# A change to a kernel

A Trainium2 kernel in raw Bass. Each change is traced through the code before it is run; then its result is given, and at the end why.

## The inputs

From the reference program:

~~~python
D_MODEL = 2048
BATCH = 1
SEQ = 512
DEPTH = 2
DEC_BATCH = 8
DEC_SEQ = 16
PAST_LEN = 128
CHUNK = 64
N_A_LAYERS = DEPTH // 2
N_B_LAYERS = DEPTH - N_A_LAYERS
MIX_WIDTH = (3 * D_MODEL) // 4
MEM_WIDTH = D_MODEL // 4
MEM_HEADS = 4
MEM_HEAD_DIM = MEM_WIDTH // MEM_HEADS
N_MEM = 256
SSM_GROUP = 16
SSM_GROUPS = MIX_WIDTH // SSM_GROUP
SSM_STATE = 64
SB_HEAD_DIM = 128
SB_HEADS = MIX_WIDTH // SB_HEAD_DIM
SB_BLOCK = 128
IN_WIDTH = 2 * MIX_WIDTH + 2 * MEM_WIDTH
OUT_WIDTH = MIX_WIDTH + MEM_WIDTH
EPS = 1e-6
DT_MIN = 1e-3
DT_MAX = 1e-1
kernel_name = 'yoco_s5_stickbreaking_stream_step'
~~~

The reference program's inputs, by name, type and shape:

~~~text
x_prompt: float32 [1, 512, 2048]
x_sample: float32 [8, 16, 2048]
cache_k: float32 [8, 128, 12, 128]
cache_v: float32 [8, 128, 12, 128]
cache_mem_k: float32 [2, 8, 256, 4, 128]
cache_mem_v: float32 [2, 8, 256, 4, 128]
state_ssm: float32 [1, 8, 96, 64, 2]
mem_prompt: float32 [1, 256, 2048]
w_in_a: float32 [1, 2048, 4096]
w_out_a: float32 [1, 2048, 2048]
g_pre_a: float32 [1, 2048]
g_post_a: float32 [1, 2048]
ssm_lam_re: float32 [1, 96, 64]
ssm_lam_im: float32 [1, 96, 64]
ssm_log_dt: float32 [1, 96]
ssm_b_re: float32 [1, 96, 64, 16]
ssm_b_im: float32 [1, 96, 64, 16]
ssm_c_re: float32 [1, 96, 16, 64]
ssm_c_im: float32 [1, 96, 16, 64]
ssm_d: float32 [1, 96, 16]
w_glu: float32 [1, 1536, 1536]
b_glu: float32 [1, 1536]
g_kv: float32 [2048]
w_kv: float32 [2048, 3072]
w_in_b: float32 [1, 2048, 4096]
w_out_b: float32 [1, 2048, 2048]
g_pre_b: float32 [1, 2048]
g_post_b: float32 [1, 2048]
w_mem_k: float32 [2, 2048, 512]
w_mem_v: float32 [2, 2048, 512]
~~~

## The kernel

This version passes the check below. Parts that the changes do not touch are left out, as marked.

~~~python
from contextlib import ExitStack
import math
import concourse.bass as bass
from concourse import mybir
F32 = mybir.dt.float32
F32R = mybir.dt.float32r
I32 = mybir.dt.int32
ALU = mybir.AluOpType
ACT = mybir.ActivationFunctionType
AX = mybir.AxisListType
ds = bass.ds
P = 128
D = 2048
KT = D // P
SEQ, NB, DSEQ = 512, 8, 16
NT = SEQ // P + 1
TOK = NT * P
HALF = TOK // 2
# ... lines 19 to 24 left out
SCALE = 1.0 / math.sqrt(P)
G, ST, GH = 96, 64, 16
PAIRS = G // 2
STEPS = 8
NC = TOK // STEPS
PC = SEQ // STEPS
JB = 8
BATCHES = PAIRS // JB
# ... lines 33 to 44 left out
class Order:
    def __init__(self, eng, sem):
        self.eng, self.sem, self.n, self.start = eng, sem, 0, None
# ... lines 48 to 51 left out
    def count(self):
        return self.n if self.start is None else self.start[1] * self.start[2] + self.n
    def wait(self):
        self.eng.wait_ge(self.sem, self.count())
    def enter(self, i, per):
        self.start = (self.n, i, per)
    def leave(self, times):
        base, i, per = self.start
        assert self.n - base == per, (self.n - base, per)
        self.n = base + per * times
        self.start = None
def build(nc, io, out, scr):
    with ExitStack() as ctx:
        def sb(name, shape, dt=F32):
            return ctx.enter_context(nc.sbuf_tensor(name, shape, dt))
        def sem(name):
            return ctx.enter_context(nc.semaphore(name))
        ctx.enter_context(nc.allow_non_contiguous_dma(reason="small tables and states"))
        XH, XL = sb("XH", [P, KT, TOK], F32R), sb("XL", [P, KT, TOK], F32R)
        WH = sb("WH", [P, RING, 1024], F32R)
# ... lines 72 to 78 stand in the diff
        FN = 22688
        FA = sb("FA", [P, FN])
        PS = ctx.enter_context(nc.psum_tensor("PS", [P, 8, 512], F32))
        def place(shapes, at=0):
            views = []
            for shape in shapes:
                n = int(math.prod(shape))
                v = FA[:, at:at + n]
                names = "abcde"[:len(shape)]
                if len(shape) > 1:
                    v = v.rearrange("p (" + " ".join(names) + ") -> p " + " ".join(names),
                                    **{names[k]: shape[k] for k in range(len(shape))})
                views.append(v)
                at += n
            assert at <= FN, at
            return views
# ... lines 95 to 98 left out
        phases = {}
        at = 0
        for name, w, kts, cw, gcol, chunks, upc in (
                ("mem", None, 2, RW, None, 4, 8),
                ("in_a", io["w_in_a"][0], 4, CW, 0, 16, 4),
                ("glu", io["w_glu"][0], 3, CW, None, 6, 4),
                ("out_a", io["w_out_a"][0], 2, RW, None, 4, 8),
                ("kv", io["w_kv"], 2, RW, 16, 6, 8),
# ... lines 107 to 113 left out
        for ph in phases.values():
# ... lines 115 to 119 left out
        def load_unit(eng, ph, U, k, src):
# ... lines 121 to 123 left out
            eng.dma_start(wview(RAW, slot, ph), src).then_inc(s_ld[slot], 16)
        def split_high(eng, ph, U, k):
            slot = k % RING
            eng.wait_ge(s_ld[slot], (U - slot) * (16 // RING) + 16)
            if ph.gcol is None:
                n = ph.kts * ph.cw
                eng.activation(WH[:, slot, 0:n], RAW[:, slot, 0:n], ACT.Copy).then_inc(s_wh, 1)
            else:
                for kt in range(ph.kts):
                    g = ph.gcol + (k % ph.upc) * ph.kts + kt
                    ins = eng.activation(wview(WH, slot, ph)[:, kt, :], wview(RAW, slot, ph)[:, kt, :], ACT.Copy,
                                         scale=vec[:, g:g + 1])
                ins.then_inc(s_wh, 1)
        def split_low(eng, ph, U, k):
# ... lines 138 to 140 left out
            if ph.gcol is None:
                eng.tensor_tensor(WL[:, slot, 0:n], RAW[:, slot, 0:n], WH[:, slot, 0:n].bitcast(F32),
                                  ALU.subtract).then_inc(s_wl, 1)
# ... lines 144 to 151 left out
        def ahead(split, eng, ph, U, k):
            if isinstance(U, int):
                if U + LEAD < UNITS:
                    nph, nk = TABLE[U + LEAD]
                    split(eng, nph, U + LEAD, nk)
            else:
                split(eng, ph, U + LEAD, (k + LEAD) % ph.upc)
# ... lines 159 to 174 left out
        s_st = {n: [sem(f"stage_stored_{n}{k}") for k in range(2)] for n in ("mem", "in_a", "in_b")}
        s_par, s_parT, s_parE = sem("params_loaded"), sem("params_turned"), sem("params_copied")
        s_zero = sem("zeros_set")
# ... lines 178 to 289 left out
        def complex_product(eng, mine, dst, a, b, t, ready=None):
# ... lines 291 to 322 left out
        def ssm_pool(pool, i):
            pool.wait_ge(s_cT, i + 1)
            pool.wait_ge(s_memset, 1)
            for q in range(2):
                for j, name in enumerate(("ssm_c_re", "ssm_c_im")):
                    src = io[name][0].rearrange("(x j q) h p -> x q j h p", q=2, j=JB)[ds(i, 1), q].rearrange("o j h p -> (o j) h p")
                    pool.dma_start(CR[:, j, q * ST:q * ST + ST], src).then_inc(s_crd, 16)
            src = io["state_ssm"][0].rearrange("b (x j q) p r -> x b j (q p r)", q=2, j=JB)[ds(i, 1)].rearrange("o b j f -> (o b) j f")
            pool.dma_start(SR[0:64, :], src).then_inc(s_crd, 16)
            loop_wait(pool, s_bv, i + 1)
            for j, name in enumerate(("ssm_b_re", "ssm_b_im")):
                src = io[name][0].rearrange("(x j q) p h -> x (q p) j h", q=2, j=JB)[ds(i, 1)].rearrange("o m j h -> (o m) j h")
                pool.dma_start(BR[:, j, :, :], src).then_inc(s_brd, 16)
        def ssm_small(pool, i):
            def load_u():
# ... lines 338 to 340 left out
                src = scr["in_a"][ds(i * 2, 2)].rearrange("m (g h) (s c) -> s h (m g) c", h=GH, s=STEPS)
                for s in range(STEPS):
                    pool.dma_start(U[s * GH:s * GH + GH, :, :], src[s]).then_inc(s_u, 16)
            def spread_lags():
# ... lines 345 to 347 left out
                src = scr["lags"].rearrange("(x g) h m -> x h g m", g=2 * JB)[ds(i, 1)].rearrange("o h g m -> (o h) g m")
# ... lines 349 to 467 left out
        def ssm_act(act, mine, i):
# ... lines 469 to 475 left out
            def second():
# ... lines 477 to 506 left out
        def ssm_dve(dve, mine, i):
            tt = dve.tensor_tensor
            def level(lv):
# ... lines 510 to 522 left out
                for k in range(2):
                    new = W[:, k, :, s:PC]
# ... lines 525 to 538 left out
            def second():
# ... lines 540 to 544 left out
            def fourth():
# ... lines 546 to 549 left out
                for step in range(2):
# ... lines 551 to 559 left out
                    for k in range(2):
                        new = sample[:, k, :, :, step]
# ... lines 562 to 565 left out
                for q in range(2):
                    r = slice(q * ST, q * ST + ST)
                    dve.tensor_copy(HPZ[r, :, q, :, 1:PC], W[r, :, :, 0:PC - 1])
                    new = HPZ[r, :, q, :, PC:NC].rearrange("p r j (b k) -> p r j b k", k=2)
# ... lines 570 to 592 left out
        MQ, AM = place([(MH, TOK), (MIXB, TOK)], at=FN - KT * TOK)
# ... lines 594 to 606 left out
        SLOT = {(k, b): sl for k, b, sl in ROWS}
# ... lines 608 to 624 left out
        def mem_pe(pe, l, place_):
            for kind, t in [(k, t) for q, k, t in MEM_STEPS if q == place_]:
                if kind in "KP":
# ... lines 628 to 632 left out
                    if kind == "K":
                        layer_wait(pe, l, f"rows{SLOT['K', t]}", 16 * NTH["K", t])
                        src = MROWS[:, SLOT["K", t]]
# ... lines 636 to 698 left out
        def mem_queries_dve(dve, l):
# ... lines 700 to 708 left out
            for a in range(2):
                src = MQ[:, :, SEQ:TOK].rearrange("p h (m a i) -> p h m a i", a=2, i=DSEQ)[:, :, :, a, :]
# ... lines 711 to 719 left out
        def mem_act(act, l, unit):
            def exps(t):
# ... lines 722 to 726 left out
                for h in range(MH):
                    ins = act.activation(MPR[:, h, :], PS[:, 4 + h // 2, (h % 2) * NM:(h % 2 + 1) * NM], ACT.Exp,
                                         bias=sm[:, t % 2, 1, h:h + 1], scale=SCALE, accum_out=sm[:, t % 2, 2, h:h + 1])
# ... lines 730 to 758 left out
        def mem_dve(dve, mine, l, unit):
# ... lines 760 to 782 left out
            for kind, t in [(k, t) for q, k, t in MEM_STEPS if q // 4 == unit]:
# ... lines 784 to 789 left out
                elif kind == "P":
                    if t:
                        layer_wait(dve, l, "values", min(t, NT - 1))
# ... lines 793 to 809 left out
                elif kind == "A":
                    layer_wait(dve, l, "values", t + 1)
# ... lines 812 to 827 left out
        def mem_pool(pool, l, then):
            pool.memset(QZ[:], 0.0).then_inc(mm["zeros"], 1)
            for n, (kind, b, slot) in enumerate(ROWS):
                if n == 1:
                    pool.dma_start(QRAW if l == 0 else MQ[:], scr[SRC[l]][2 * MIXB:2 * MIXB + MH].rearrange("k p n -> p k n")).then_inc(mm["q_loaded"], 16)
                    pool.dma_start(MS[:], scr[SRC[l]][2 * MIXB + MH:NBLK].rearrange("k p n -> p k n")).then_inc(mm["g_loaded"], 16)
# ... lines 834 to 838 left out
                for k, x, _ in last:
                    if (k, x) in TURN:
                        layer_wait(pool, l, "turned", TURN[k, x] + 1)
                    elif k == "s":
                        layer_wait(pool, l, "scores", NT)
                    elif x < 0:
                        layer_wait(pool, l, "values", NT - 1)
                    else:
                        layer_wait(pool, l, "value_stream", x + 1)
                if kind == "K":
                    src = out["mem_k_prompt"][l, 0] if b == 0 else io["cache_mem_k"][l, b - 1]
                else:
                    src = out["mem_v_prompt"][l, 0] if b < 0 else io["cache_mem_v"][l, b]
                if (kind, b) == ("V", 0):
                    pool.memset(PTZ[:], 0.0).then_inc(mm["zeros"], 1)
                pool.dma_start(MROWS[:, slot], src.rearrange("(t p) h d -> p t (h d)", p=P)).then_inc(mm[f"rows{slot}"], 16)
# ... lines 855 to 858 left out
        SG, GT, GS = place([(2, TOK), (2, TOK), (2, TOK)])
        GB1, = place([(TOK,)], at=FN - KT * TOK - TOK)
        F_Y, F_A, F_B = 0, MIXB, MIXB + KT
        ORDER_A = list(range(MIXB, KT)) + list(range(MIXB))
        GATE_BLOCKS = [0, 1, 8, 9, 10, 11]
# ... lines 864 to 871 left out
        def fill_high(act, first, k):
            xh, xl, e = fill_views(first, k)
            act.activation(xh, e, ACT.Copy).then_inc(s_fh, 1)
        def fill_low(dve, first, n, k):
            xh, xl, e = fill_views(first, k)
            dve.wait_ge(s_fh, first + n + 1)
            dve.tensor_tensor(xl, e, xh.bitcast(F32), ALU.subtract).then_inc(s_fl, 1)
        s_osq = [sem(f"out_squared{l}") for l in range(2)]
        s_osum, s_x1, s_x1st = sem("out_summed"), sem("residual_ready"), sem("x1_stored")
# ... lines 881 to 894 stand in the diff
        def sb_pe(pe, i, r):
            h = i * 2 + r
            def turn():
                pe.wait_ge(s_kr, h * 48 + 48)
                pe.wait_ge(s_oe, h * 3 + 2)
                for x in range(4):
                    for j in range(4 * x, min(4 * x + 4, 13)):
                        ins = pe.transpose(PS[:, 4 + x, (j % 4) * P:(j % 4 + 1) * P], KR[:, j, :], ident[:])
                    if x == 3:
                        pe.wait_ge(s_zero, 4)
                        ins = pe.transpose(PS[:, 7, P:2 * P], OST[:], ident[:])
# ... lines 906 to 936 stand in the diff
                pe.matmul(PS[:, 7, P:], VR[:, 1, :], WT[:, 1, 0:3 * P], start=False, stop=False, **kw)
                pe.matmul(PS[:, 7, 2 * P:], VR[:, 2, :], WT[:, 2, 0:2 * P], start=False, stop=False, **kw)
                pe.matmul(PS[:, 7, 3 * P:], VR[:, 3, :], WT[:, 2, 2 * P:3 * P], start=False, stop=True, **kw).then_inc(s_o, 1)
                pe.matmul(PS[:, 4, 0:P], WT[:, 1, 3 * P:], VR[:, 4, :], start=True, stop=False, **kw)
                for a in range(2):
                    for m in range(4):
# ... lines 943 to 959 stand in the diff
                    pool.dma_start(dst[:, 0:4, :], a).then_inc(s, 16)
                    a = out[f"{name}_sample"].rearrange("b i h d -> h (b i) d")[ds(h, 1)].rearrange("o p d -> (o p) d")
# ... lines 962 to 1013 stand in the diff
                act.activation(OS[:, 0:SEQ], PS[:, 7, :], ACT.Copy).then_inc(s_oe, 1)
                act.wait_ge(s_o, h * 2 + 4)
# ... lines 1016 to 1037 stand in the diff
        def _(sp):
            def src_wide(w, k, kts, c0, cw):
                return w.rearrange("(k p) n -> p k n", p=P)[:, k * kts:(k + 1) * kts, c0:c0 + cw] if isinstance(c0, int) \
                    else w.rearrange("(k p) n -> p k n", p=P)[:, k * kts:(k + 1) * kts, ds(c0, cw)]
            ph = phases["mem"]
            for U in range(4 * ph.upc):
                if U < 4:
                    c = slice(U * RW, U * RW + RW)
# ... lines 1046 to 1050 left out
            def chunk(ph, n, col):
                for k in range(ph.upc):
                    load_unit(sp, ph, ph.first + ph.upc * n + k, k, src_wide(ph.w, k, ph.kts, col, ph.cw))
            def projections(ph):
                chunk(ph, 0, 0)
                with sp.Fori(0, BATCHES) as i:
                    chunk(ph, 2 * i + 1, i * CW + CW)
                    chunk(ph, 2 * i + 2, i * CW + 10 * CW)
                for n in range(13, 16):
                    chunk(ph, n, (n - 6) * CW)
# ... lines 1061 to 1079 left out
        def unit_stationary(pe, ph, U, k, n, between=None):
            pe.wait_ge(s_wl, U + 1)
            pe.wait_ge(s_wh, U + 1)
            wh, wl = wview(WH, k % RING, ph), wview(WL, k % RING, ph)
            for q in range(4):
                m, h = q // 2, q % 2
                if between:
                    between(q)
                if k == 0 and not (isinstance(n, int) and n == 0):
                    pe.wait_ge(s_ev[ph.name], 4 * n - 3 + q)
                for kt in range(ph.kts):
                    last = k == ph.upc - 1 and kt == ph.kts - 1
                    x = (slice(None), k * ph.kts + kt, slice(h * HALF, h * HALF + HALF))
                    w = (slice(None), kt, slice(m * P, m * P + P))
                    ins = three(pe, PS[:, q, 0:HALF], wh[w], wl[w], XH[x], XL[x], k == 0 and kt == 0, last)
                if q == 3:
                    ins.then_inc(s_wu, 1)
                elif k == ph.upc - 1:
                    ins.then_inc(s_bank[ph.name], 1)
        def unit_moving(pe, ph, U, k, n, tiles, fill=None, bank=0, sets=1, ready=None):
# ... lines 1100 to 1189 left out
        def _(pe):
# ... lines 1191 to 1222 left out
            def chunk(ph, n):
                for k in range(ph.upc):
                    unit_stationary(pe, ph, ph.upc * n + ph.first + k, k, n)
# ... lines 1226 to 1228 left out
            def chunks_with_memory(ph, l):
                for n in range(13, 16):
                    for k in range(ph.upc):
                        at = ((n - 13) * 3 + k) * 4
                        if l == 1 and at == 4:
                            pe.wait_ge(s_oe, 39)
# ... lines 1235 to 1282 left out
            turn_x1(pe, 3)
            row_chunks(phases["kv"], ready=x1_ready)
            pe.wait_ge(s_ev["kv"], 30)
            ph = phases["in_b"]
# ... lines 1287 to 1298 stand in the diff
            chunks_with_memory(ph, 1)
            pe.wait_ge(s_ev["in_b"], 64)
            row_chunks(phases["out_b"], (F_B, ORDER_B), last=1)
            last_chunk(phases["out_b"])
        @block.scalar
        def _(act):
            mine = Order(act, s_act)
            def store_memory(n, t):
                if n:
                    act.wait_ge(s_st["mem"][t], 16 * n)
# ... lines 1309 to 1311 left out
                act.dma_start(dst[P * t:P * t + P, :], EST[:, t, 0:RW]).then_inc(s_st["mem"][t], 16)
# ... lines 1313 to 1317 left out
            split_high(act, ph, 0, 0)
            memory_quarter(1)
            split_high(act, ph, 1, 1)
            for U in range(ph.first, ph.first + 4 * ph.upc):
# ... lines 1322 to 1324 left out
                if U == 3:
                    act.wait_ge(s_parT, 1)
                    act.activation(vec[:, 0:60], PS[:, 7, 0:60], ACT.Copy).then_inc(s_vec, 1)
# ... lines 1328 to 1347 left out
            def store_blocks(name, n, col, q):
                m, h = q // 2, q % 2
                ph = phases[name]
                if h == 0:
                    if not (isinstance(n, int) and n == 0):
                        act.wait_ge(s_st[name][m], n * 16)
                bank_full(act, ph, n, q, 4)
                act.activation(EST[:, m, h * HALF:h * HALF + HALF], PS[:, q, 0:HALF], ACT.Copy).then_inc(s_ev[name], 1)
                if h == 1:
                    act.wait_ge(s_ev[name], n * 4 + q + 1)
                    dst = scr[name][ds(col * 2 + m, 1)].rearrange("o p n -> (o p) n") if not isinstance(col, int) \
                        else scr[name][col * 2 + m]
                    act.dma_start(dst, EST[:, m, :]).then_inc(s_st[name][m], 16)
            def chunk(name, n, col, aux=()):
                ph = phases[name]
                for k in range(ph.upc):
                    ahead(split_high, act, ph, ph.upc * n + ph.first + k, k)
                    if k < len(aux) and aux[k]:
                        aux[k]()
                for q in range(4):
                    store_blocks(name, n, col, q)
            for t in range(2):
                act.wait_ge(s_st["mem"][t], 64)
# ... lines 1371 to 1377 left out
            for n in range(13, 16):
                for k in range(ph.upc):
# ... lines 1380 to 1389 left out
                    if n == 15 and k:
                        act.wait_ge(s_wu, U)
                        for kb in range(4 * k - 4, 4 * k):
                            act.wait_ge(s_gel, kb + 1)
# ... lines 1394 to 1397 left out
            for n in range(ph.chunks):
                for k in range(ph.upc):
# ... lines 1400 to 1405 left out
                    if n == ph.chunks - 1 and k:
                        act.wait_ge(s_wu, ph.upc * n + ph.first + k)
                        for kb in range(3 * k - 3, 3 * k):
                            act.wait_ge(s_gm, kb + 1)
                            fill_high(act, F_A, kb)
                    if k < 2:
                        kb = 2 * n + k
                        act.wait_ge(s_gt[k], 16 * (n + 1))
                        if kb >= 2:
                            act.wait_ge(s_gm, kb - 1)
                        act.activation(GS[:, k, :], GT[:, k, :], ACT.Sigmoid).then_inc(s_gs, 1)
                for q in range(4):
# ... lines 1418 to 1421 left out
                    act.activation(SG[:, m, h * HALF:h * HALF + HALF], PS[:, q, 0:HALF], ACT.Sigmoid,
                                   bias=vec[:, 48 + 2 * n + m:49 + 2 * n + m]).then_inc(s_ev["glu"], 1)
            for kb in range(9, MIXB):
                act.wait_ge(s_gm, kb + 1)
# ... lines 1426 to 1464 left out
            def kv_chunk(n, name, col):
                for k in range(ph.upc):
                    ahead(split_high, act, ph, ph.upc * n + ph.first + k, k)
                for t in range(NT):
# ... lines 1469 to 1471 left out
                    act.activation(KV_STAGE[:, t, :], PS[:, t, :], ACT.Copy).then_inc(s_ev["kv"], 1)
                for t in range(NT):
# ... lines 1474 to 1476 left out
                    act.dma_start(dst[:, ds(col, RW)], KV_STAGE[:, t, :]).then_inc(s_kvst[t], 16)
            kv_chunk(0, "k", 0)
            with act.Fori(1, 3) as i:
                kv_chunk(i, "k", i * RW)
            with act.Fori(3, 5) as i:
# ... lines 1482 to 1495 stand in the diff
            act.wait_ge(s_kt, 53)
            act.wait_ge(s_oss, 208)
            act.activation(OS[:, SEQ:TOK], PS[:, 7, P:2 * P], ACT.Copy).then_inc(s_oe, 1)
            act.wait_ge(s_oe, 39)
            act.dma_start(sample_out(BATCHES * 2, 1)[0], OS[:, SEQ:TOK]).then_inc(s_oss, 16)
            for m in range(2):
                act.wait_ge(s_st["in_b"][m], 208)
            for n in range(13, 16):
                for k in range(ph.upc):
                    U = ph.upc * n + ph.first + k
                    ahead(split_high, act, ph, U, k)
# ... lines 1507 to 1538 left out
        def _(dve):
# ... lines 1540 to 1565 left out
            def chunk(ph, n, aux=()):
                for k in range(ph.upc):
                    ahead(split_low, dve, ph, ph.upc * n + ph.first + k, k)
                    if k < len(aux) and aux[k]:
                        aux[k]()
# ... lines 1571 to 1592 left out
            for n in range(ph.chunks):
# ... lines 1594 to 1601 left out
                for m in range(2):
                    kb = 2 * n + m
                    dve.wait_ge(s_gs, kb + 1)
                    mine(dve.tensor_tensor(GS[:, m, :], GS[:, m, :], GT[:, m, :], ALU.mult))
                    mine.wait()
                    mine(dve.tensor_tensor(AM[:, kb, :], AM[:, kb, :], GS[:, m, :], ALU.mult))
                    mine.wait()
                    dve.wait_ge(s_ev["glu"], 4 * n + 2 * m + 2)
                    dve.tensor_tensor(AM[:, kb, :], AM[:, kb, :], SG[:, m, :], ALU.mult).then_inc(s_gm, 1)
            for kb in range(9, MIXB):
                fill_low(dve, F_A, 4 + kb, kb)
            def out_row(l, n, t):
# ... lines 1614 to 1617 left out
                if n == ph.chunks - 1:
                    k = NT + 2 * NT * l + t
                    dve.tensor_reduce(ss[:, k:k + 1], ss4[:, l, t:t + 1, :], AX.X, ALU.add).then_inc(s_osum, 1)
# ... lines 1621 to 1630 left out
            def residual(l, t):
# ... lines 1632 to 1636 left out
                dve.scalar_tensor_tensor(out=OUTROW[:, t, :], in0=OUTROW[:, t, :], scalar=rstd[:, k:k + 1], in1=RES[slot],
                                         op0=ALU.mult, op1=ALU.add).then_inc(s_x1, 1)
            def diagonal(t):
# ... lines 1640 to 1642 left out
                dve.tensor_scalar(DIAGS[:, t % 2, :], ident[:], rstd[:, 10 + t:11 + t], None, ALU.mult).then_inc(s_dg, 1)
# ... lines 1644 to 1667 left out
            turned_low(dve, 11)
            ph = phases["kv"]
            with dve.Fori(0, 5) as i:
                chunk(ph, i)
            chunk(ph, 5)
# ... lines 1673 to 1681 stand in the diff
                    ahead(split_low, dve, ph, ph.upc * n + ph.first + k, k)
                    if n == 13 and k == 0:
                        mem_queries_dve(dve, 1)
                    if k < 3:
                        mem_dve(dve, mine, 1, (n - 13) * 3 + k)
# ... lines 1687 to 1692 left out
                        if 0 <= j < 6:
                            kb = GATE_BLOCKS[j]
                            dve.wait_ge(s_gb_ld, 16 * (j + 1))
                            dve.tensor_tensor(AM[:, kb, :], AM[:, kb, :], GB1[:], ALU.mult).then_inc(s_gd, 1)
                            dve.wait_ge(s_gd1, j + 1)
                            dve.wait_ge(s_gd, j + 1)
                            dve.tensor_tensor(AM[:, kb, :], AM[:, kb, :], GB1[:], ALU.mult).then_inc(s_gd2, 1)
# ... lines 1700 to 1702 left out
                for q in range(4):
                    m, h, kb = q // 2, slice(q % 2 * HALF, q % 2 * HALF + HALF), 2 * (n - 12) + q // 2
                    dve.wait_ge(s_gsq, 4 * (n - 13) + q + 1)
                    dve.tensor_tensor(EST[:, m, h], PS[:, q, 0:HALF], EST[:, m, h], ALU.mult).then_inc(s_ev["in_b"], 1)
                    dve.wait_ge(s_ev["in_b"], 4 * n + q + 1)
                    dve.tensor_tensor(AM[:, kb, h], AM[:, kb, h], EST[:, m, h], ALU.mult).then_inc(s_gq, 1)
# ... lines 1709 to 1711 left out
            for t in range(NT):
                out_row(1, 3, t)
                residual(1, t)
        @block.gpsimd
        def _(pool):
# ... lines 1717 to 1728 stand in the diff
            for a, b, name in ((0, 16, "g_pre_a"), (16, 32, "g_kv"), (32, 48, "g_pre_b"), (48, 60, "b_glu")):
                v = io[name] if name == "g_kv" else io[name][0]
                pool.dma_start(VROW[a:b, :], v.rearrange("(k p) -> k p", p=P)).then_inc(s_vecd, 16)
            for j, name in enumerate(("ssm_lam_re", "ssm_lam_im")):
                pool.dma_start(PRM[0:48, j, :], io[name][0].rearrange("(j q) p -> j (q p)", q=2)).then_inc(s_par, 16)
            pool.dma_start(PRL[0:48, :], io["ssm_log_dt"][0].rearrange("(j q) -> j q", q=2)).then_inc(s_par, 16)
# ... lines 1735 to 1741 stand in the diff
            inverse_rms(pool, mine, 2, s_sq, 3, s_rs)
            inverse_rms(pool, mine, 3, s_sq, 4, s_rs)
            inverse_rms(pool, mine, 4, s_sq, 5, s_rs)
            ssm_params_pool(pool, mine)
            pool.wait_ge(s_xt, 4 * (NT + 2))
            pool.memset(TZ[:], 0.0).then_inc(s_zero, 1)
            pool.memset(HPZ[:], 0.0).then_inc(s_zero, 1)
            with pool.Fori(0, BATCHES) as i:
# ... lines 1750 to 1753 left out
            for m in range(2):
                pool.wait_ge(s_st["in_a"][m], 208)
            pool.wait_ge(s_yst, 896)
            pool.wait_ge(s_fst, 224)
            def load_y():
                y = scr["y"].rearrange("(k g) h n -> k (g h) n", k=MIXB)
# ... lines 1760 to 1763 left out
            for m in range(2):
                pool.wait_ge(s_st["in_a"][m], 256)
            for kb in range(MIXB):
                if kb >= 2:
                    pool.wait_ge(s_gm, kb - 1)
                pool.dma_start(GT[:, kb % 2, :], scr["in_a"][MIXB + kb]).then_inc(s_gt[kb % 2], 16)
# ... lines 1770 to 1775 left out
            def x1_root(t):
                pool.wait_ge(s_x1, t + 1)
                pool.dma_start(scr["x1"][P * t:P * t + P, :], OUTROW[:, t, :]).then_inc(s_x1st, 16)
# ... lines 1779 to 1788 left out
            x1_root(3)
            out_root(0, 4)
            x1_root(4)
            pool.wait_ge(s_x1st, 80)
            for t in range(NT):
# ... lines 1794 to 1803 stand in the diff
            pool.wait_ge(s_oss, 16 * 14)
            def load_heads():
                for k in range(2):
                    pool.dma_start(AM[:, 6 * k:6 * k + 6, 0:SEQ], scr["out_b"][6 * k:6 * k + 6, :, 0:SEQ].rearrange("k p n -> p k n")).then_inc(s_am[k], 16)
                    pool.dma_start(AM[:, 6 * k:6 * k + 6, SEQ:], sample_out(6 * k + 1, 6).rearrange("k p n -> p k n")).then_inc(s_am[k], 16)
# ... lines 1809 to 1811 left out
            for t in range(NRES):
                pool.dma_start(RES[t], scr["x1"][P * t:P * t + P, :]).then_inc(s_resd[t], 16)
            for t in range(NT):
                out_root(1, t)
                pool.wait_ge(s_x1, NT + t + 1)
                if t + NRES < NT:
                    pool.dma_start(RES[t], scr["x1"][P * (t + NRES):P * (t + NRES + 1), :]).then_inc(s_resd[t], 16)
# ... lines 1819 to 1821 left out
_OUTS = [("y_prompt", (1, SEQ, D)), ("y_sample", (NB, DSEQ, D)), ("k_prompt", (1, SEQ, HEADS, P)), ("v_prompt", (1, SEQ, HEADS, P)),
         ("k_sample", (NB, DSEQ, HEADS, P)), ("v_sample", (NB, DSEQ, HEADS, P)), ("ssm_prompt", (1, 1, G, ST, 2)),
         ("ssm_sample", (1, NB, G, ST, 2)), ("mem_k_prompt", (2, 1, NM, MH, P)), ("mem_v_prompt", (2, 1, NM, MH, P))]
_SCRATCH = [("in_a", (NBLK, P, TOK)), ("in_b", (NBLK, P, TOK)), ("y", (G, GH, TOK)), ("lags", (G, GH, P)),
            ("out_a", (KT, P, TOK)), ("out_b", (KT, P, TOK)), ("x1", (TOK, D))]
def kernel(**inputs):
# ... lines 1828 to 1833 left out
    for name in inputs:
        a = _np.ascontiguousarray(inputs[name])
        arrays[f"in_{name}_dram"] = a
        io[name] = nc.dram_tensor(f"in_{name}_dram", a.shape, _mybir.dt.from_np(a.dtype), kind="ExternalInput").ap()
    out = {name: nc.dram_tensor(f"out_{name}", shape, F32, kind="ExternalOutput").ap() for name, shape in _OUTS}
    scr = {name: nc.dram_tensor(f"scratch_{name}", shape, F32, kind="Internal").ap() for name, shape in _SCRATCH}
# ... lines 1840 to 1842 left out
~~~

## The check

Each version is built for the chip and then run in the instruction-level simulator with its race detector on. The run must end, and the outputs must be finite and agree with the reference within bounds. A version can fail by a data race, a semaphore race, a deadlock, NaN or inf, wrong values, a read of memory that it has not written, or a refusal by the build. The simulator fills memory that was never written with NaN and refuses most reads of bytes that still belong to an earlier tile. The race detector takes semaphore waits and drains, with what follows from them, as order. Queue order serves between TensorE's matmuls and transposes, except in the row-tile case below; on another engine it does not order a compute instruction's write after an earlier compute instruction's read, whatever the distance. It also counts as data races, when nothing orders them, two engines on one PSUM bank and 32-partition quadrant, reads included; two matmuls from different row tiles of one tiling mode into one bank and quadrant; and two Pool instructions in which different Q7 cores both read or both write the same 16 partitions, the cores being counted from each operand's start partition. A wait on an engine's compute instruction covers its earlier compute instructions. Most reads of SBUF or PSUM bytes last written under another tensor's name are refused, padding included.

## Change 1, to the kernel above

~~~diff
--- before.py
+++ after.py
@@ -72,7 +72,7 @@
         WL = sb("WL", [P, RING, 1024], F32R)
         RAW = nc.alloc_sbuf_tensor_at("RAW", [P, RING, 1024], F32, offset=WL_AT)
         EST = sb("EST", [P, 2, TOK])
-        ident, tri, ones = sb("ident", [P, P]), sb("tri", [P, P]), sb("ones", [P, P])
+        ident = sb("ident", [P, P])
         vec = sb("vec", [P, 64])
         ss, rstd, nhalf = sb("ss", [P, 32]), sb("rstd", [P, 32]), sb("nhalf", [P, NT])
         marks = sb("marks", [1, 40])
@@ -881,14 +881,23 @@
         s_gb = sem("g_post_loaded")
         KV_STAGE, = place([(NT, RW)])
         s_kvst = [sem(f"kv_stored{t}") for t in range(NT)]
-        KR, VR, KTB, QR, QT, TP, SP_, WT, SUM1, SUM0, OS, WZ, OST = place(
-            [(13, P), (13, P), (13, P), (TOK,), (TOK,), (3, 512), (3, 512), (3, 512), (2 * P,), (3 * P,), (TOK,), (2, P), (P,)])
-        s_q, s_qt, s_kr, s_vr = sem("q_rows"), sem("q_scaled"), sem("k_rows"), sem("v_rows")
-        s_kt, s_kte, s_z, s_t = sem("k_turned"), sem("k_copied"), sem("z_ready"), sem("softplus_tail")
-        s_sp, s_spm, s_sum, s_e = sem("softplus_ready"), sem("softplus_masked"), sem("later_sums"), sem("exponent_ready")
-        s_w, s_wm, s_o, s_oe, s_ost, s_oss = sem("weights_exp"), sem("weights_masked"), sem("head_product"), sem("head_copied"), sem("head_stored"), sem("head_sample_stored")
-        DIAG = [(0, 0), (1, 0), (2, 0), (2, 2 * P)]
-        NEW = (1, 3 * P)
+        KR, VR, KTB, QR, QZB, ZM, TP, RL, WQ, WT, MASK, OS, WZ, OST = place(
+            [(13, P), (13, P), (13, P), (2, TOK), (2, P), (3, 512), (3, 512), (3, 512), (3, 512), (3, 512), (3, 512), (TOK,), (2, P), (P,)])
+        s_q, s_qz, s_kr, s_vr = sem("q_rows"), sem("q_padded"), sem("k_rows"), sem("v_rows")
+        s_kt, s_kte, s_z, s_zm = sem("k_turned"), sem("k_copied"), sem("z_ready"), sem("z_masked")
+        s_ab, s_t, s_rl, s_e = sem("magnitudes"), sem("softplus_tail"), sem("positive_part"), sem("exponent_ready")
+        s_w, s_wt, s_wte, s_o = sem("weights_exp"), sem("weights_turned"), sem("weights_copied"), sem("head_product")
+        s_oe, s_ost, s_oss = sem("head_copied"), sem("head_stored"), sem("head_sample_stored")
+        ROW_TILES = [[(3, 0, 512)], [(2, 0, 384), (0, 384, 512)], [(1, 0, 256), (4, 256, 512)]]
+        MASKED = [(0, 384), (1, 256), (1, 384), (2, P), (2, 384)]
+        TURNED = [[((3, kb), kb * P) for kb in range(4)], [((2, kb), kb * P) for kb in range(3)] + [((0, 0), 384)],
+                  [((1, kb), kb * P) for kb in range(2)] + [(("past", 0), 256), (("new", 0), 384)]]
+        def turned_at(t, kb):
+            if t == "past":
+                return 6, 384
+            if t == "new":
+                return 5, 384
+            return [(4, t * P), (5, (t - 1) * P), (6, (t - 2) * P), (6, 256)][kb]
         def sample_out(k0, n):
             v = scr["out_b"][MIXB:KT].rearrange("k p n -> (k p n)").rearrange("(x p m) -> x p m", p=P, m=P)
             return v[ds(k0, n)].rearrange("o p m -> (o p) m") if not isinstance(k0, int) else v[k0:k0 + n]
@@ -906,31 +915,30 @@
                     ins.then_inc(s_kt, 1)
             def scores():
                 pe.wait_ge(s_kte, h * 4 + 4)
-                pe.wait_ge(s_qt, h + 2)
-                pe.matmul(PS[:, 4, :], KTB[:, 0, :], QT[:, 0:SEQ], start=True, stop=False, skip_group_check=True)
-                pe.matmul(PS[:, 5, 0:3 * P], KTB[:, 1, :], QT[:, P:SEQ], start=True, stop=False, skip_group_check=True)
-                pe.matmul(PS[:, 5, 3 * P:], KTB[:, 4, :], QT[:, SEQ:TOK], start=False, stop=False, skip_group_check=True)
-                pe.matmul(PS[:, 6, 0:2 * P], KTB[:, 2, :], QT[:, 2 * P:SEQ], start=True, stop=False, skip_group_check=True)
-                pe.matmul(PS[:, 6, 2 * P:3 * P], KTB[:, 3, :], QT[:, 3 * P:SEQ], start=False, stop=False, skip_group_check=True)
-                for b in range(NB):
-                    ins = pe.matmul(PS[:, 6, 3 * P + DSEQ * b:3 * P + DSEQ * (b + 1)], KTB[:, 5 + b, :],
-                                    QT[:, SEQ + DSEQ * b:SEQ + DSEQ * (b + 1)], start=False, stop=False, skip_group_check=True)
+                pe.wait_ge(s_q, i * 16 + 16)
+                pe.wait_ge(s_qz, h + 1)
+                keys = KTB[:].rearrange("p j m -> p (j m)")
+                kw = dict(stop=True, skip_group_check=True)
+                pe.matmul(PS[:, 4, :], QR[:, r, 3 * P:4 * P], keys[:, 0:4 * P], start=True, **kw).then_inc(s_z, 1)
+                pe.matmul(PS[:, 5, 0:3 * P], QR[:, r, 2 * P:3 * P], keys[:, 0:3 * P], start=True, **kw)
+                pe.matmul(PS[:, 5, 3 * P:], QR[:, r, 0:P], keys[:, 0:P], start=False, **kw).then_inc(s_z, 1)
+                pe.matmul(PS[:, 6, 0:2 * P], QR[:, r, P:2 * P], keys[:, 0:2 * P], start=True, **kw)
+                pe.matmul(PS[:, 6, 3 * P:], QR[:, r, SEQ:TOK], KTB[:, 4, :], start=False, **kw)
+                for a in range(2):
+                    for m in range(4):
+                        ins = pe.matmul(PS[32 * m:32 * m + 32, 6, 2 * P:3 * P], QZB[:, a, 32 * m:32 * m + 32], KTB[:, 5 + 2 * m + a, :],
+                                        start=False, stop=(a == 1), skip_group_check=True)
                 ins.then_inc(s_z, 1)
-            def exponents():
-                pe.wait_ge(s_spm, h + 1)
-                pe.wait_ge(s_sum, h + 1)
-                pe.wait_ge(s_t, h + 1)
-                kw = dict(start=False, stop=False, skip_group_check=True)
-                pe.matmul(PS[:, 4, P:], ones[:], SUM0[:], **kw)
-                pe.matmul(PS[:, 5, P:3 * P], ones[:], SUM1[:], **kw)
-                pe.matmul(PS[:, 6, P:2 * P], ones[:], SP_[:, 2, 2 * P:3 * P], **kw)
-                pe.matmul(PS[:, 6, 3 * P:], ones[:], SP_[:, 1, 3 * P:], **kw)
+            def turn_weights():
                 for x in range(3):
-                    ins = pe.matmul(PS[:, 4 + x, :], tri[:], SP_[:, x, :], start=False, stop=True, skip_group_check=True)
-                    ins.then_inc(s_e, 1)
+                    pe.wait_ge(s_w, h * 3 + 1 + x)
+                    for (t, kb), c in TURNED[x]:
+                        bank, at = turned_at(t, kb)
+                        ins = pe.transpose(PS[:, bank, at:at + P], WQ[:, x, c:c + P], ident[:])
+                ins.then_inc(s_wt, 1)
             def values():
-                pe.wait_ge(s_wm, h + 1)
-                pe.wait_ge(s_w, h * 3 + 3)
+                pe.wait_ge(s_wte, h * 2 + 2)
+                pe.wait_ge(s_oe, h * 3 + 3)
                 pe.wait_ge(s_vr, h * 48 + 48)
                 kw = dict(skip_group_check=True)
                 pe.matmul(PS[:, 7, :], VR[:, 0, :], WT[:, 0, :], start=True, stop=False, **kw)
@@ -943,17 +951,34 @@
                         ins = pe.matmul(PS[32 * m:32 * m + 32, 4, 0:P], WZ[:, a, 32 * m:32 * m + 32], VR[:, 5 + 2 * m + a, :],
                                         start=False, stop=(a == 1), **kw)
                 ins.then_inc(s_o, 1)
-            return turn, scores, exponents, values
+            return turn, scores, turn_weights, values
         def loop_wait(pool, s, count):
             count = pool.snap(pool.to_reg(count))
             pool.wait_ge(s_memset, 1)
             pool.wait_ge(s, count)
-        def sb_pool(pool, mine, i):
+        def sb_prepare(pool):
+            pool.memset(MASK[:], 0.0).then_inc(s_zero, 1)
+            pool.wait_ge(s_zero, 6)
+            for n, (x, c) in enumerate(MASKED):
+                v = MASK[:, x, c:c + P]
+                ins = pool.affine_select(out=v, in_=v, compare_op=ALU.is_gt, fill=-1e30, base=0, pattern=[[-1, P]], channel_multiplier=1)
+            ins.then_inc(s_zero, 1)
+            pool.memset(QZB[:], 0.0).then_inc(s_zero, 1)
+            pool.wait_ge(s_zero, 8)
+            x, c = MASKED[-1]
+            v = MASK[:, x, c:c + P].rearrange("p (b i) -> p b i", b=NB)
+            pool.affine_select(out=v, in_=v, compare_op=ALU.is_ge, fill=-1e30, base=DSEQ - 1,
+                               pattern=[[DSEQ, NB], [0, DSEQ]], channel_multiplier=-1).then_inc(s_zero, 1)
+            for m in range(2):
+                pool.wait_ge(s_st["in_b"][m], 16)
+            pool.dma_start(QR[:], scr["in_b"][0:2].rearrange("k p n -> p k n")).then_inc(s_q, 16)
+        def sb_pool(pool, i):
             for r in range(2):
                 h = i * 2 + r
-                loop_wait(pool, s_kt, h * 4 + 4)
                 for name, dst, s in (("k", KR, s_kr), ("v", VR, s_vr)):
-                    if name == "v":
+                    if name == "k":
+                        loop_wait(pool, s_kt, h * 4 + 4)
+                    else:
                         loop_wait(pool, s_o, h * 2 + 2)
                     hd = (slice(None), slice(None), ds(h, 1))
                     a = out[f"{name}_prompt"][0].rearrange("(t p) h d -> h p t d", p=P)[ds(h, 1)].rearrange("o p t d -> (o p) t d")
@@ -962,52 +987,54 @@
                     pool.dma_start(dst[:, 4, :], a).then_inc(s, 16)
                     a = io[f"cache_{name}"].rearrange("b p h d -> h p b d")[ds(h, 1)].rearrange("o p b d -> (o p) b d")
                     pool.dma_start(dst[:, 5:13, :], a).then_inc(s, 16)
-                for src, ready, done in ((SP_, s_sp, s_spm), (WT, s_w, s_wm)):
-                    loop_wait(pool, ready, h * 3 + 3)
-                    for x, c in DIAG + [NEW]:
-                        v = src[:, x, c:c + P]
-                        ins = pool.affine_select(out=v, in_=v, compare_op=ALU.is_gt, fill=0.0, base=0, pattern=[[1, P]], channel_multiplier=-1)
-                    mine(ins)
-                    loop_wait(pool, mine.sem, mine.count())
-                    v = src[:, NEW[0], NEW[1]:NEW[1] + P].rearrange("p (b i) -> p b i", b=NB)
-                    pool.affine_select(out=v, in_=v, compare_op=ALU.is_ge, fill=0.0, base=0,
-                                       pattern=[[-DSEQ, NB], [0, DSEQ]], channel_multiplier=1).then_inc(done, 1)
+                for x in range(3):
+                    loop_wait(pool, s_zm, h * 3 + 1 + x)
+                    pool.tensor_scalar(RL[:, x, :], ZM[:, x, :], 0.0, None, ALU.max).then_inc(s_rl, 1)
+            for m in range(2):
+                loop_wait(pool, s_st["in_b"][m], i * 32 + 32)
+            loop_wait(pool, s_z, i * 6 + 6)
+            loop_wait(pool, s_qz, i * 2 + 2)
+            src = scr["in_b"][ds(i * 2 + 2, 2)].rearrange("k p n -> p k n")
+            pool.dma_start(QR[:], src).then_inc(s_q, 16)
         def sb_act(act, i, r):
             h = i * 2 + r
             def turn():
-                for m in range(2):
-                    act.wait_ge(s_st["in_b"][m], i * 32 + 16)
-                act.wait_ge(s_qt, h + 1)
-                act.dma_start(QR[:], scr["in_b"][ds(h, 1)].rearrange("o p n -> (o p) n")).then_inc(s_q, 16)
-                act.wait_ge(s_z, h + 1)
-                for x in range(4):
-                    n = min(4, 13 - 4 * x)
-                    act.wait_ge(s_kt, h * 4 + 5 + x)
-                    act.activation(KTB[:, 4 * x:4 * x + n, :], PS[:, 4 + x, 0:n * P].rearrange("p (j m) -> p j m", m=P), ACT.Copy).then_inc(s_kte, 1)
+                act.wait_ge(s_q, i * 16 + 16)
+                act.wait_ge(s_zero, 9)
+                for a in range(2):
+                    src = QR[:, r, SEQ:TOK].rearrange("p (m a i) -> p a m i", a=2, i=DSEQ)[:, a]
+                    ins = act.activation(QZB[:, a, :].rearrange("p (m a i) -> p a m i", a=2, i=DSEQ)[:, a], src, ACT.Copy)
+                ins.then_inc(s_qz, 1)
+                act.wait_ge(s_kt, h * 4 + 5)
+                act.activation(KTB[:, 0:4, :], PS[:, 4, :].rearrange("p (j m) -> p j m", m=P), ACT.Copy).then_inc(s_kte, 1)
+                act.wait_ge(s_kt, h * 4 + 8)
+                act.activation(KTB[:, 12, :], PS[:, 7, 0:P], ACT.Copy).then_inc(s_kte, 1)
                 act.wait_ge(s_oss, h * 16 + 16)
                 act.activation(OS[:, SEQ:TOK], PS[:, 7, P:2 * P], ACT.Copy).then_inc(s_oe, 1)
                 act.wait_ge(s_oe, h * 3 + 3)
                 act.dma_start(sample_out(h, 1), OS[:, SEQ:TOK]).then_inc(s_oss, 16)
-                act.wait_ge(s_q, h * 16 + 16)
-                act.activation(QT[:], QR[:], ACT.Copy, scale=SCALE).then_inc(s_qt, 1)
             def softplus():
-                act.wait_ge(s_z, h + 2)
-                act.activation(TP[:], PS[:, 4:7, :], ACT.Abs).then_inc(s_ab, 1)
-                act.wait_ge(s_ab, h * 2 + 1)
-                act.activation(TP[:], TP[:], ACT.Exp, scale=-1.0).then_inc(s_ab, 1)
-                act.wait_ge(s_ab, h * 2 + 2)
-                act.activation(TP[:], TP[:], ACT.Ln, bias=1.0).then_inc(s_t, 1)
+                for x in range(3):
+                    act.wait_ge(s_zm, h * 3 + 1 + x)
+                    act.activation(TP[:, x, :], ZM[:, x, :], ACT.Abs).then_inc(s_ab, 1)
+                for x in range(3):
+                    act.wait_ge(s_ab, h * 6 + 1 + x)
+                    act.activation(TP[:, x, :], TP[:, x, :], ACT.Exp, scale=-1.0).then_inc(s_ab, 1)
+                for x in range(3):
+                    act.wait_ge(s_ab, h * 6 + 4 + x)
+                    act.activation(TP[:, x, :], TP[:, x, :], ACT.Ln, bias=1.0).then_inc(s_t, 1)
             def exponential():
-                act.wait_ge(s_o, h * 2 + 2)
+                for x in range(3):
+                    act.wait_ge(s_e, h * 3 + 1 + x)
+                    act.activation(WQ[:, x, :], ZM[:, x, :], ACT.Exp).then_inc(s_w, 1)
+            def copy_weights():
+                act.wait_ge(s_wt, h + 1)
                 act.wait_ge(s_zero, 5)
-                for x in range(2):
-                    act.wait_ge(s_e, h * 3 + 1 + x)
-                    act.activation(WT[:, x, :], PS[:, 4 + x, :], ACT.Exp).then_inc(s_w, 1)
-                act.wait_ge(s_e, h * 3 + 3)
+                act.activation(WT[:, 2, 0:3 * P], PS[:, 6, 0:3 * P], ACT.Copy)
                 past = PS[:, 6, 3 * P:].rearrange("p (m a i) -> p a m i", a=2, i=DSEQ)
                 for a in range(2):
-                    act.activation(WZ[:, a, :].rearrange("p (m a i) -> p a m i", a=2, i=DSEQ)[:, a], past[:, a], ACT.Exp)
-                act.activation(WT[:, 2, 0:3 * P], PS[:, 6, 0:3 * P], ACT.Exp).then_inc(s_w, 1)
+                    ins = act.activation(WZ[:, a, :].rearrange("p (m a i) -> p a m i", a=2, i=DSEQ)[:, a], past[:, a], ACT.Copy)
+                ins.then_inc(s_wte, 1)
             def output():
                 act.wait_ge(s_ost, h * 16 + 16)
                 act.wait_ge(s_o, h * 2 + 3)
@@ -1016,22 +1043,32 @@
                 act.activation(OST[:], PS[:, 4, 0:P], ACT.Copy).then_inc(s_oe, 1)
                 act.wait_ge(s_oe, h * 3 + 4)
                 act.dma_start(scr["out_b"][ds(h, 1)].rearrange("o p n -> (o p) n")[:, 0:SEQ], OS[:, 0:SEQ]).then_inc(s_ost, 16)
-            return turn, softplus, exponential, output
-        s_ab = sem("magnitudes")
+            return turn, softplus, exponential, copy_weights, output
         def sb_dve(dve, mine, i, r):
             h = i * 2 + r
-            def softplus():
-                dve.wait_ge(s_t, h + 1)
+            def turn():
+                for x in range(1, 3):
+                    dve.wait_ge(s_kt, h * 4 + 5 + x)
+                    dve.tensor_copy(KTB[:, 4 * x:4 * x + 4, :], PS[:, 4 + x, :].rearrange("p (j m) -> p j m", m=P)).then_inc(s_kte, 1)
+            def later_sums():
                 for x in range(3):
-                    dve.scalar_tensor_tensor(out=SP_[:, x, :], in0=PS[:, 4 + x, :], scalar=0.0, in1=TP[:, x, :],
-                                             op0=ALU.max, op1=ALU.add).then_inc(s_sp, 1)
-                dve.wait_ge(s_spm, h + 1)
-                mine(dve.tensor_copy(SUM1[:, 0:P], SP_[:, 2, 0:P]))
-                mine(dve.tensor_tensor(SUM1[:, P:], SP_[:, 2, P:2 * P], SP_[:, 2, 2 * P:3 * P], ALU.add))
-                mine(dve.tensor_copy(SUM0[:, 0:P], SP_[:, 1, 0:P]))
-                mine.wait()
-                dve.tensor_tensor(SUM0[:, P:], SP_[:, 1, P:3 * P], SUM1[:], ALU.add).then_inc(s_sum, 1)
-            return softplus
+                    dve.wait_ge(s_z, h * 3 + 1 + x)
+                    dve.wait_ge(s_zero, 9)
+                    dve.scalar_tensor_tensor(out=ZM[:, x, :], in0=PS[:, 4 + x, :], scalar=SCALE, in1=MASK[:, x, :],
+                                             op0=ALU.mult, op1=ALU.add).then_inc(s_zm, 1)
+                for x in range(3):
+                    dve.wait_ge(s_rl, h * 3 + 1 + x)
+                    dve.wait_ge(s_t, h * 3 + 1 + x)
+                    for _, a, b in ROW_TILES[x]:
+                        seg = slice(b - 1, a - 1 if a else None, -1)
+                        mine(dve.tensor_tensor_scan(TP[:, x, seg], RL[:, x, seg], TP[:, x, seg], 0.0, ALU.add, ALU.add))
+                    mine.wait()
+                    dve.tensor_tensor(ZM[:, x, :], ZM[:, x, :], TP[:, x, :], ALU.subtract).then_inc(s_e, 1)
+            def copy_weights():
+                dve.wait_ge(s_wt, h + 1)
+                dve.tensor_copy(WT[:, 0, :], PS[:, 4, :])
+                dve.tensor_copy(WT[:, 1, :], PS[:, 5, :]).then_inc(s_wte, 1)
+            return turn, later_sums, copy_weights
         DVE_SSM = 78
         block = ctx.enter_context(nc.Block())
         @block.sync
@@ -1287,12 +1324,13 @@
             chunk(ph, 0)
             with pe.Fori(0, BATCHES) as i:
                 first, second = sb_pe(pe, i, 0), sb_pe(pe, i, 1)
-                plan = {0: [first[0]], 1: [first[1]], 3: [first[2]], 4: [first[3], second[0]], 5: [second[1]], 7: [second[2]]}
+                plan = {(0, 2): first[0], (1, 0): first[1], (3, 2): first[2], (4, 0): first[3],
+                        (4, 2): second[0], (5, 0): second[1], (7, 2): second[2]}
+                def at(x):
+                    return lambda q: plan[x, q]() if (x, q) in plan else None
                 for x in range(8):
-                    for f in plan.get(x, ()):
-                        f()
                     n = i * 2 + 1 + x // 4
-                    unit_stationary(pe, ph, (i * 2 + 1 + x // 4) * 4 + ph.first + x % 4, x % 4, n)
+                    unit_stationary(pe, ph, (i * 2 + 1 + x // 4) * 4 + ph.first + x % 4, x % 4, n, at(x))
                 second[3]()
             pe.wait_ge(s_oe, 38)
             pe.transpose(PS[:, 7, P:2 * P], OST[:], ident[:]).then_inc(s_kt, 1)
@@ -1482,14 +1520,20 @@
                 kv_chunk(i, "v", i * RW - 3 * RW)
             kv_chunk(5, "v", 2 * RW)
             chunk("in_b", 0, 0)
+            ph = phases["in_b"]
             with act.Fori(0, BATCHES) as i:
-                first, second = sb_act(act, i, 0), sb_act(act, i, 1)
-                def between():
-                    first[3]()
-                    second[0]()
-                chunk("in_b", i * 2 + 1, i + 1, [first[0], first[1], None, first[2]])
-                chunk("in_b", i * 2 + 2, i + 10, [between, second[1], None, second[2]])
-                second[3]()
+                for r in range(2):
+                    turn, softplus, exponential, copy_weights, output = sb_act(act, i, r)
+                    n, col = i * 2 + 1 + r, i + (10 if r else 1)
+                    for k, f in enumerate((turn, softplus, exponential, None)):
+                        ahead(split_high, act, ph, ph.upc * n + ph.first + k, k)
+                        if f:
+                            f()
+                    store_blocks("in_b", n, col, 0)
+                    copy_weights()
+                    for q in range(1, 4):
+                        store_blocks("in_b", n, col, q)
+                    output()
             ph = phases["in_b"]
             def load_gate(j):
                 act.dma_start(GB1[:], scr["in_b"][MIXB + GATE_BLOCKS[j]]).then_inc(s_gb_ld, 16)
@@ -1673,9 +1717,10 @@
             ph = phases["in_b"]
             chunk(ph, 0)
             with dve.Fori(0, BATCHES) as i:
-                mine.enter(i, 6)
-                chunk(ph, i * 2 + 1, [None, sb_dve(dve, mine, i, 0)])
-                chunk(ph, i * 2 + 2, [None, sb_dve(dve, mine, i, 1)])
+                mine.enter(i, 10)
+                for r in range(2):
+                    turn, later_sums, copy_weights = sb_dve(dve, mine, i, r)
+                    chunk(ph, i * 2 + 1 + r, [turn, later_sums, None, copy_weights])
                 mine.leave(BATCHES)
             for n in range(13, 16):
                 for k in range(ph.upc):
@@ -1717,12 +1762,8 @@
             mine = Order(pool, s_pool)
             mine(pool.memset(ident[:], 0.0))
             mine(pool.memset(nhalf[:], -0.5))
-            mine(pool.memset(tri[:], -1.0))
-            mine(pool.memset(ones[:], -1.0))
             mine.wait()
             mine(pool.affine_select(out=ident[:], in_=ident[:], compare_op=ALU.not_equal, fill=1.0, base=0,
-                                    pattern=[[-1, P]], channel_multiplier=1))
-            mine(pool.affine_select(out=tri[:], in_=tri[:], compare_op=ALU.is_ge, fill=0.0, base=0,
                                     pattern=[[-1, P]], channel_multiplier=1))
             mine.wait()
             pool.memset(marks[0:1, 0:1], 0.0).then_inc(s_memset, 1)
@@ -1735,7 +1776,7 @@
             pool.dma_start(DRW[0:G, :], io["ssm_d"][0]).then_inc(s_par, 16)
             pool.memset(BB[:], 0.0).then_inc(s_zero, 1)
             prime_ssm(pool)
-            for k, (s, n) in enumerate(((s_oe, 2), (s_kt, 4), (s_qt, 1), (s_z, 1), (s_o, 2), (s_ost, 16), (s_oss, 16))):
+            for k, (s, n) in enumerate(((s_oe, 2), (s_kt, 4), (s_o, 2), (s_ost, 16), (s_oss, 16))):
                 pool.memset(marks[0:1, 20 + k:21 + k], 0.0).then_inc(s, n)
             inverse_rms(pool, mine, 0, s_sq, 1, s_rs)
             inverse_rms(pool, mine, 1, s_sq, 2, s_rs)
@@ -1794,10 +1835,10 @@
                 pool.wait_ge(s_kvst[t], 96)
             pool.memset(OST[:], 0.0).then_inc(s_zero, 1)
             pool.memset(WZ[:], 0.0).then_inc(s_zero, 1)
+            sb_prepare(pool)
             with pool.Fori(0, BATCHES) as i:
-                mine.enter(i, 4)
-                sb_pool(pool, mine, i)
-                mine.leave(BATCHES)
+                sb_pool(pool, i)
+            pool.wait_ge(s_q, 16 * (BATCHES + 1))
             for m in range(2):
                 pool.wait_ge(s_st["in_b"][m], 208)
             pool.wait_ge(s_ost, 16 * 13)
~~~

### Trace

1. The diff, in order.
- `tri` and `ones` go; `ident` stays.
- The `place` list gains QZB, ZM, RL, WQ, MASK and a two-head QR; it loses QT, SP_, SUM0 and SUM1. Semaphores are renamed, and the tables ROW_TILES, MASKED, TURNED and `turned_at` are added.
- PE: scores now have query rows in banks 4 to 6; 12 weight transposes replace `exponents`; the waits of `values` change.
- Pool: `sb_prepare` is new; `sb_pool` makes RL and reloads QR.
- ACT: `turn` fills QZB and two KTB parts; softplus runs per bank; `copy_weights` is new.
- DVE: copies two KTB parts, masks, scans, subtracts, and copies two WT parts.
- PE hooks become (x, q) pairs; the ACT loop is rewritten; `mine.enter(i, 10)` on DVE; two primes are dropped; a closing `s_q` wait is added.

2. Space. The 14 names meet 3+1+1+6+1+1+1 = 14 shapes. Sum: 4992 + 1280 + 256 + 9216 + 640 + 256 + 128 = 16768 words, against FN = 22688. WQ is 11136..12672, WT ends at 14208, MASK at 15744, OS at 16384, WZ at 16640, OST at 16768.

3. Does the growth strike a later view? MQ starts at 12448, AM at 15008, and GB1 covers 11808..12448. `load_heads` follows `s_oss` 224 and `s_ost` 208. Both rest on head 11's outputs, so the MASK, WT and WZ readers are finished. GB1 falls in WQ, whose last reader is the PE transposes; ACT passed `act.wait_ge(s_wt, h + 1)` before its gate loads. QR's unused last load is closed by `pool.wait_ge(s_q, 16 * (BATCHES + 1))` = 112. Earlier tenants: `s_kvst` 96 ends the kv phase before `sb_prepare`.

4. `s_zero`. BB 1, TZ 2, HPZ 3, OST 4, WZ 5, MASK memset 6 (waited for), the selects 7, QZB 8 (waited for), last select 9. ACT and DVE wait for 9. The five first selects are disjoint, and the second select on (2,384) follows the wait for 8. All start at partition 0, so the Q7 cores match.

5. Mask values. Partition is query, column is key. `is_gt` on p - c keeps strictly earlier keys. The places are tile 3 at (0,384), tile 2 at (1,256), tile 0 at (1,384), tile 1 at (2,128), and new keys at (2,384). The second keeps 15 + 16b - p >= 0, which with p > c leaves the same batch. This is the old condition transposed.

6. QR reloads. Chunk 0 writes blocks 0 and 1; chunk 2i+1 with col i+1 writes 2i+2 and 2i+3. Pool waits `s_st` i*32+32: i=0 gives 32 (two chunks), i=3 gives 128, i=5 gives 192 (chunks 0..11). Blocks 12, 13 at i=5 are written. Overwriting QR needs both readers finished: `s_z` i*6+6 covers PE, `s_qz` i*2+2 covers ACT. Consumers wait for `s_q` 16, 64, 96 at i = 0, 3, 5, and no later load starts before they pass.

7. Scores. Bank 4 gets tile 3 with 512 keys. In bank 5, 0:384 starts and 384:512 has start=False on cleared bits. Bank 6 starts with 0:256; 384:512 and the quadrant writes at 256:384 find clear bits, a=0 overwrites and a=1 adds. The Trainium skill's PSUM page says `first_mm` clears the whole bank on the quadrants written, here all four. QZB zeros the other batch's 16 columns, so each row receives one product. Every column read is written.

8. KTB. ACT copies banks 4 and 7 and DVE banks 5 and 6: two increments each, and PE waits for h*4+4, the full sum. ACT waits h*4+5 and +8, DVE +6 and +7, agreeing with prime 4 and four transposes groups per head. PE is by then in another bank. KTB's old reader, the previous scores, is earlier PE work covered by `s_kt`.

9. Softplus chain. DVE writes ZM[x] on `s_z` h*3+1+x, whose prime was removed to match; h=0 gives 1..3, h=6 gives 19..21, h=11 gives 34..36. Pool makes RL; ACT makes Abs, Exp, Ln with `s_ab` at h*6+1..3, then +4..6. DVE waits `s_rl` and `s_t` before changing TP and ZM, so both foreign reads are over. Scans per head: 1+2+2 = 5, twice is 10, as entered. `mine.wait()` precedes the subtraction that reads TP.

10. Can the next head overwrite too early? ZM at h+1 needs `s_z`, issued by PE after `turn_weights` waited all three `s_w`, so ACT has read ZM. TP and RL are rewritten after the next `s_zm`, which covers DVE's earlier reads. WQ is rewritten after ACT's `s_wt` wait. No gap remains.

11. Values. Reversed `seg` runs b-1 down to a: 511..0, 383..0 and 511..384, 255..0 and 511..256. Adding RL and the tail inclusively gives z minus the sum over this and later keys, as `tri` and `ones` did. In (4,256,512) new keys are scanned before past keys, correct. A masked entry has relu 0, exp(-1e30)=0, ln 1=0, and final weight 0; no inf. The scale applies once, in ZM. Are the negative step and the scan operands legal? Step -1 is an ordinary pattern on the skill's VectorE page; the operands are SBUF in the same quadrant. How the AP slicer treats `slice(511, None, -1)` is not printed.

12. Transposes. Tile 3 goes to (4,384), (5,256), (6,128), (6,256); tile 2 to (4,256), (5,128), (6,0); tile 0 to (4,0); tile 1 to (4,128), (5,0); past (6,384), new (5,384). That is twelve distinct slots matching the WT and WZ uses in `values`. The first starts after `s_w`, which follows `s_e`, issued after all three DVE PSUM reads. Then DVE reads banks 4 and 5, ACT bank 6; PE waits `s_wte` 2h+2 for both.

13. Bank 7 and bank 4. ACT reads bank 7 for `s_oe` 3h+3, and `values` waits for that before overwriting. The next `turn` waits 3(h+1)+2 = 3h+5, the OST copy. After head 11 the count is 38, and `s_kt` reaches 4+48+1 = 53. WT[2] and WZ are rewritten after `s_wt`, past the old products.

14. Progress. PE (0,2) needs K and the previous output; ACT ran that output before its k=0 work. Scores at (1,0) feed DVE k=1, Pool and ACT k=1; ACT exponentials follow at k=2. PE stops at (3,2) after q=0 of unit 3, so ACT can store q0, then reach `copy_weights`. PE passes (3,2) on `s_w`, already issued. Values at (4,0) need `s_wte`; ACT stores q1..q3 and then outputs, and PE's (4,2) turn needs K and that output. Pool's V wait is for the previous head, whose values precede this head's turn. RING, LEAD and part of the split waits are left out; splits at each k stay before the added work. No cycle shows.

15. Nothing found fails. The riskiest access is DVE's in-place rewriting of ZM beside Pool and ACT readers, closed by `dve.wait_ge(s_rl, h * 3 + 1 + x)`, the `s_t` wait beside it, and next head's `s_z`. Residual doubt lies in the reversed slices and left-out lines. The forecast is a pass.

Verdict before the run: it passes the check (chance of passing: 82 in 100).

### Result

The version passed the check. It also gave the right result on a Trainium2 chip.

## Why change 1 passed

A near version failed with a data race:

~~~text
PsumBankConflict: PSUM bank conflict (core 0): Activation READ(PS) and the earlier DVE READ(PS) both use PSUM bank 7, partitions 0-31, and nothing orders them: the earlier instruction is DVE instruction #1302 and engine Activation is only synchronized with DVE instructions through #1292.
Prior Instruction I-10836 : DVE TensorCopy wait:S[k_turned]>=R[DVE_tmp_10833] out=[dt.float32@FA_set+4864:[[22688, 128], [1, 128]]] in=[dt.float32@PS_set+3584:[[4096, 128], [1, 128]]]  update:S[k_copied]++1
[cut]
~~~

From that version to this one (the hunks that bear on the fault; 2 others are left out):

~~~diff
--- before.py
+++ after.py
@@ -1006,9 +1006,9 @@
                     ins = act.activation(QZB[:, a, :].rearrange("p (m a i) -> p a m i", a=2, i=DSEQ)[:, a], src, ACT.Copy)
                 ins.then_inc(s_qz, 1)
-                for x in range(2):
-                    act.wait_ge(s_kt, h * 4 + 5 + x)
-                    act.activation(KTB[:, 4 * x:4 * x + 4, :], PS[:, 4 + x, :].rearrange("p (j m) -> p j m", m=P), ACT.Copy).then_inc(s_kte, 1)
+                act.wait_ge(s_kt, h * 4 + 5)
+                act.activation(KTB[:, 0:4, :], PS[:, 4, :].rearrange("p (j m) -> p j m", m=P), ACT.Copy).then_inc(s_kte, 1)
+                act.wait_ge(s_kt, h * 4 + 8)
+                act.activation(KTB[:, 12, :], PS[:, 7, 0:P], ACT.Copy).then_inc(s_kte, 1)
                 act.wait_ge(s_oss, h * 16 + 16)
-                act.wait_ge(s_kt, h * 4 + 8)
                 act.activation(OS[:, SEQ:TOK], PS[:, 7, P:2 * P], ACT.Copy).then_inc(s_oe, 1)
                 act.wait_ge(s_oe, h * 3 + 3)
@@ -1031,5 +1031,5 @@
                 act.wait_ge(s_wt, h + 1)
                 act.wait_ge(s_zero, 5)
-                act.activation(WT[:, 0, :], PS[:, 4, :], ACT.Copy)
+                act.activation(WT[:, 2, 0:3 * P], PS[:, 6, 0:3 * P], ACT.Copy)
                 past = PS[:, 6, 3 * P:].rearrange("p (m a i) -> p a m i", a=2, i=DSEQ)
                 for a in range(2):
@@ -1048,8 +1048,7 @@
             h = i * 2 + r
             def turn():
-                dve.wait_ge(s_kt, h * 4 + 7)
-                dve.tensor_copy(KTB[:, 8:12, :], PS[:, 6, :].rearrange("p (j m) -> p j m", m=P)).then_inc(s_kte, 1)
-                dve.wait_ge(s_kt, h * 4 + 8)
-                dve.tensor_copy(KTB[:, 12, :], PS[:, 7, 0:P]).then_inc(s_kte, 1)
+                for x in range(1, 3):
+                    dve.wait_ge(s_kt, h * 4 + 5 + x)
+                    dve.tensor_copy(KTB[:, 4 * x:4 * x + 4, :], PS[:, 4 + x, :].rearrange("p (j m) -> p j m", m=P)).then_inc(s_kte, 1)
             def later_sums():
                 for x in range(3):
@@ -1068,6 +1067,6 @@
             def copy_weights():
                 dve.wait_ge(s_wt, h + 1)
-                dve.tensor_copy(WT[:, 1, :], PS[:, 5, :])
-                dve.tensor_copy(WT[:, 2, 0:3 * P], PS[:, 6, 0:3 * P]).then_inc(s_wte, 1)
+                dve.tensor_copy(WT[:, 0, :], PS[:, 4, :])
+                dve.tensor_copy(WT[:, 1, :], PS[:, 5, :]).then_inc(s_wte, 1)
             return turn, later_sums, copy_weights
         DVE_SSM = 78
~~~

The likeliest break is the split of PSUM reads between ACT and DVE. Now ACT alone reads bank 7: `act.wait_ge(s_kt, h * 4 + 8)`, then `act.activation(KTB[:, 12, :], PS[:, 7, 0:P], ACT.Copy)`, then the `OS` copy from `PS[:, 7, P:2 * P]`. DVE takes banks 5 and 6.

In the near version DVE ran `dve.tensor_copy(KTB[:, 12, :], PS[:, 7, 0:P])`, while ACT read the same bank after the same `s_kt` count. Two waits on one PE count order neither reader against the other. The message fits: its input is PS_set+3584, which is 7 × 512. Its output is FA_set+4864, which is KTB's 3328 plus 12 × 128. The ACT partner is likely the `OS` copy, since the message is cut.

The weight copies had the same pattern in bank 6: DVE read 0:384 and ACT read `PS[:, 6, 3 * P:]`, both behind `s_wt`. No run shows that pair (not run). Now ACT reads all of bank 6 and DVE reads banks 4 and 5.

The rule stands in the check, in the message, and on the Trainium skill's PSUM page, which counts disjoint columns and read against read.

The trace in hindsight. The forecast was right. Steps 8 and 12 carry it: they give each bank one reading engine, but never ask what happens if two engines read one bank, which is the failure of the near version. Step 13 checks bank 7 only against PE's overwrites. Step 14 is false in "PE stops at (3,2) after q=0 of unit 3": `between(q)` runs before the matmuls of its q, so q=0 and q=1 are both issued by then. The conclusion about progress stands. The result settles step 11's doubt over `slice(511, None, -1)`. Step 14 also rested on left-out RING, LEAD and split lines, and the pass shows no deadlock there.

To carry over. When PSUM evacuation is divided between ACT and DVE, list every read of each bank by engine. Two engines that wait on the same PE count are not ordered against each other by that wait, so when nothing else orders them, disjoint columns of one bank and 32-partition quadrant still conflict.
